# A change to a kernel

A Trainium2 kernel in Tile. Each change is traced through the code before it is run; then its result is given, and at the end why.

## The inputs

From the reference program:

~~~python
D_MODEL = 1024
BATCH = 1
SEQ = 512
DEPTH = 1
CHUNK = 64
N_META = 16
EPS = 1e-6
D_MIX = D_MODEL
M_HEADS = 4
M_HEAD_DIM = (D_MIX // 2) // M_HEADS
M_WIDTH = M_HEADS * M_HEAD_DIM
CONV_W = 4
F_HEADS = 8
F_HEAD_DIM = (D_MIX - M_WIDTH) // F_HEADS
F_WIDTH = F_HEADS * F_HEAD_DIM
Q_BLOCK = 128
PROJ_SIZES = (M_WIDTH, M_WIDTH, M_WIDTH, M_WIDTH, M_HEADS, M_HEADS, F_WIDTH, F_WIDTH, F_WIDTH, F_HEADS)
PROJ_DIM = 4 * M_WIDTH + 2 * M_HEADS + 3 * F_WIDTH + F_HEADS
PEER_HEADS = 8
N_KEYS = 128
N_EXPERTS = N_KEYS * N_KEYS
PEER_TOPK = 16
PEER_QDIM = 256
PEER_HALF = PEER_QDIM // 2
PEER_TOKEN_BLOCK = 128
D_FF = 2816
FOURIER_GROUPS = 8
FOURIER_GROUP_DIM = 64
D_FOURIER = FOURIER_GROUPS * FOURIER_GROUP_DIM
D_SCONV = 512
SCONV_WIDTH = 3
DN_HEADS = 4
DN_HEAD_DIM = 128
D_DN = DN_HEADS * DN_HEAD_DIM
DN_CONV_WIDTH = 3
N_BRANCH = 3
PROJ_SIZES_2 = (D_FOURIER, 3 * D_SCONV, 3 * D_DN, D_DN, 2 * DN_HEADS, 2 * DN_HEADS, N_BRANCH * D_MODEL)
def setup_inputs(seed=0):
    out = dict(first_inputs(seed))
    for name, value in second_inputs(seed + 1).items():
        if name != "x":
            out[name + "_2"] = value
    return out
def setup_inputs(seed=0):
    import zlib
    import numpy as np
    out = dict(_drawn_inputs(seed))
    spreads = {}
    factors = {'b_igate': 8.0,
     'm_out_norm': 4.64,
     'f_q_norm': 8.0,
     'f_k_norm': 8.0,
     'norm_ffn': 5.503,
     'dn_norm_2': 4.165}
    for name, (base, spread) in spreads.items():
        noise = np.random.default_rng([zlib.crc32(name.encode()), seed]).standard_normal(out[name].shape)
        drawn = base * np.exp(spread * noise) if base else spread * noise
        out[name] = __import__('jax').numpy.asarray(drawn.astype(out[name].dtype))
    for name, factor in factors.items():
        out[name] = (out[name] * factor).astype(out[name].dtype)
    return out
~~~

## The kernel

This version passes the check below. Parts that the changes do not touch are left out, as marked.

~~~python
from contextlib import ExitStack
from functools import partial
import numpy as np
import concourse.bass as bass
import concourse.tile as tile
from concourse import mybir
from concourse._compat import with_exitstack
import concourse._compat as _compat
def _quiet(msg, *args, **kwargs):
    pass
_compat.warn_once_per_call_stack = _quiet
_compat.log.warn_once_per_call_stack = _quiet
# ... lines 13 to 17 left out
FR = mybir.dt.float32r
# ... lines 19 to 23 left out
OP = mybir.AluOpType
AX = mybir.AxisListType
PSUM = bass.MemoryType.PSUM
DRAM = bass.MemoryType.DRAM
D = 1024
KD = 8
SEQ = 512
META = 16
T = SEQ + META
# ... lines 33 to 35 left out
def halves(n):
    return ((0, 0, n // 2), (1, n // 2, n // 2))
def cuts(n):
    return [(c, min(128, n - c)) for c in range(0, n, 128)]
ORDER = (0, 1, 2, 5, 3, 6, 4, 7)
# ... lines 41 to 44 left out
        self.tc, self.pin = tc, False
# ... lines 46 to 49 left out
    def transpose(self, *a, **k):
        return self._run(self.tc.nc.tensor.transpose(*a, **k))
class Kern:
    def __init__(self, ctx, tc, a, out):
# ... lines 54 to 58 left out
        self.ident = c.tile([128, 128], F32, name="ident")
# ... lines 60 to 65 left out
        self.wp = ctx.enter_context(tc.tile_pool(name="wp", bufs=1))
        self.hdram = ctx.enter_context(tc.tile_pool(name="hdram", bufs=1, space=DRAM))
        self.open_h()
    def xtiles(self, n):
        return [[self.xp.tile([128, n], FR, name="%s%d" % (p, k), tag="%s%d" % (p, k)) for k in range(KD)]
                for p in ("xh", "xl")]
    def open_h(self, load=None):
        self.hpool = ExitStack()
        p = self.hpool.enter_context(self.tc.tile_pool(name="hp", bufs=1, side="right", reuse_waits="tile"))
# ... lines 75 to 87 left out
    def col(self, name, j=0):
        o = COLS[name][0] + j
        return self.cols[:, o:o + 1]
    def unit(self, src, n=1024, low="v"):
        nc = self.nc
        raw = self.wp.tile([128, 1024], F32, name="wr", bufs=3)
        wh = self.wp.tile([128, 1024], FR, name="wh", bufs=4)
        wl = self.wp.tile([128, 1024], FR, name="wl", bufs=4)
        nc.sync.dma_start(raw[:, :n], src)
        e = nc.vector if low == "v" else nc.gpsimd
        for x in (nc.scalar.activation(wh[:, :n], raw[:, :n], AF.Copy),
                  e.tensor_tensor(wl[:, :n], raw[:, :n], wh[:, :n].bitcast(F32), op=OP.subtract)):
            if x.ins.engine in self.held:
                self.tc.add_manual_dep(x.ins, self.held[x.ins.engine], mybir.DependencyInfo(
                    mybir.DependencyClass.NoSync, mybir.DependencyReason.DATA), reason="behind the start of a layer")
        return wh, wl
    def hold(self, e):
        self.held[e] = next(i.name for i in reversed(self.nc.cur_bb.bb.instructions) if i.engine == e)
    def mm3(self, out, wh, wl, xh, xl, first, last):
        t = self.pe
        return [t.matmul(out, wh, xh, start=first, stop=False), t.matmul(out, wh, xl, start=False, stop=False),
                t.matmul(out, wl, xh, start=False, stop=last)]
    def lin(self, ps, w, x, halves, nk, first=True, last=True, k0=0, m=128):
        wh, wl = w
        xh, xl = x
# ... lines 113 to 120 left out
    def lins(self, jobs, x, order):
        t = self.pe
        def step(sweep, i, j, n, k):
            for ps, w, halves in jobs:
                m = w[i].shape[1] // KD
                for hb, c0, c in halves:
                    t.matmul(ps[hb][:, :c], w[i][:, k * m:k * m + m], x[j][k][:, c0:c0 + c],
                             start=sweep == 0 and n == 0, stop=sweep == 2 and n == KD - 1)
        return [partial(step, sweep, i, j, n, k) for sweep, (i, j) in enumerate(((0, 0), (1, 0), (0, 1)))
                for n, k in enumerate(order)]
# ... lines 131 to 141 left out
        for _ in range(3):
# ... lines 143 to 151 left out
    def spread(self, ps, col, n):
        self.pe.transpose(ps[:, :n], col.to_broadcast([n, 128]), self.ident[:n, :n])
    def sumsq(self, pool, tag, tiles, n):
        nc = self.nc
        accs = []
        for i, x in enumerate(tiles):
            sq = pool.tile([128, n], F32, name="sq", tag=tag)
            nc.scalar.activation(sq, x, AF.Square)
            if i < 2:
                accs.append(sq)
            else:
                j = i % 3 // 2
                (nc.vector, nc.gpsimd)[j].tensor_tensor(accs[j], accs[j], sq, op=OP.add)
        return accs
    def split(self, dst_h, dst_l, src, g=None, parts="hl"):
        nc = self.nc
        if "h" in parts:
            nc.scalar.activation(dst_h, src, AF.Copy, scale=1.0 if g is None else g)
        if "l" in parts:
            if g is None:
                nc.vector.tensor_tensor(dst_l, src, dst_h.bitcast(F32), op=OP.subtract)
            else:
                nc.vector.scalar_tensor_tensor(dst_l, src, g, dst_h.bitcast(F32), op0=OP.mult, op1=OP.subtract)
    def block1(self):
        nc, tc, a = self.nc, self.tc, self.a
        v, s, t, gp = nc.vector, nc.scalar, self.pe, nc.gpsimd
        with ExitStack() as ctx:
            pool = lambda n, b=1, **k: ctx.enter_context(tc.tile_pool(name=n, bufs=b, reuse_waits="tile", **k))
            B = pool("b1")
            W2 = pool("b1w", 2)
            WA = pool("b1wa", 5)
            WB = pool("b1wb", 6)
            mm = pool("b1mm", 2, space=PSUM)
            at = pool("b1at", 4, space=PSUM)
            two = lambda x: x.rearrange("p (a b) -> p a b", a=2)
# ... lines 187 to 193 left out
            ws = []
# ... lines 195 to 203 left out
            first = [mm.tile([128, 2, 512], F32, name="mm") for _ in range(2)]
            accs = self.sumsq(WA, "ta", [x[:, k] for k in range(KD)], T)
            r = self.norm_rows(B, at, "at", accs, STILES)
            R = B.tile([128, T], F32, name="R")
# ... lines 208 to 275 left out
                ps = mm.tile([128, 2, 512], F32, name="mm")
# ... lines 277 to 303 left out
            t.transpose(ps0[:16, :META], frv[:META, 0], self.ident[:META, :META])
            frh = WA.tile([16, T], FR, name="frh", tag="ta")
            frl = WA.tile([16, T], FR, name="frl", tag="ta")
            self.split(frh[:, META:], frl[:, META:], ps[:16])
            self.split(frh[:, :META], frl[:, :META], ps0[:16, :META])
            for i in range(4):
                for hb, c0, n in HALVES:
# ... lines 311 to 314 left out
                    v.scalar_tensor_tensor(kc, kc, self.col("f_k_norm"), ps[:, :n], op0=OP.mult, op1=OP.mult)
# ... lines 316 to 318 left out
                v.scalar_tensor_tensor(fq[:, i], fq[:, i], self.col("f_q_norm"), ps, op0=OP.mult, op1=OP.mult)
            def tm(u0, tiles, evac):
                us = [self.unit(a["w1t"][u0 + i]) for i in range(4)]
                for j in tiles:
                    c0, n = STILES[j]
                    ps = mm.tile([128, 2, 512], F32, name="mm")
                    for k in range(KD):
                        wh, wl = (w[:, (k % 2) * 512:(k % 2) * 512 + 512] for w in us[k // 2])
                        self.mm3(ps[:n, 0], xh[k][:, c0:c0 + n], xl[k][:, c0:c0 + n], wh, wl,
# ... lines 328 to 330 left out
            tm(0, range(5), lambda j, n, ps: s.activation(vf[:n, j], ps, AF.Copy, scale=r[:n, j:j + 1]))
            def fox(h):
                i, P = h // 2, slice(64 * (h % 2), 64 * (h % 2) + 64)
# ... lines 334 to 337 left out
                for j in range(1, 5):
                    c0 = STILES[j][0]
                    q = fq[P, i, c0 - META:c0 - META + 128]
                    p = WB.tile([128, T], F32, name="p", tag="tb")
# ... lines 342 to 360 left out
                    for jj in range(1, j + 1):
                        t.transpose(tp[:, 128 * jj - 128:128 * jj], p[:, STILES[jj][0]:STILES[jj][0] + 128], self.ident)
                    t.transpose(pm[:META, 128 * j - 128:128 * j], p[:, :META], self.ident)
# ... lines 364 to 366 left out
                    else:
                        s.activation(pT, tp[:, :128 * j], AF.Copy)
# ... lines 369 to 373 left out
                for j in range(4):
                    vs = slice(64 * h, 64 * h + 64)
# ... lines 376 to 383 left out
            mkk, mq = self.h[:, :4], self.h[:, 4:, :SEQ]
            for u in range(8):
# ... lines 386 to 388 left out
                v.tensor_tensor(two(z[:, 4:]), ps[:, :, :264], R2, op=OP.mult)
                isq, i = u >= 4, u % 4
                o0, n = (META, SEQ) if isq else (0, T)
                f = 4 * i if isq else 16 + 4 * i
                y = WA.tile([128, T], F32, name="cy", tag="ta")
                v.tensor_scalar(y[:, :n], z[:, 1 + o0:1 + o0 + n], self.col("conv_qk", f), None, op0=OP.mult)
                for w in range(1, 4):
                    v.scalar_tensor_tensor(y[:, :n], z[:, 1 + w + o0:1 + w + o0 + n], self.col("conv_qk", f + w),
# ... lines 397 to 400 left out
            tm(4, range(5), lambda j, n, ps: s.activation(
                vm[:n, j, :, :128], ps.rearrange("p (h d) -> p h d", h=4), AF.Copy, scale=r[:n, j:j + 1]))
            hss = B.tile([128, 4, 4], F32, name="hss")
            ym = B.tile([128, 4, 512], F32, name="ym", tag="fk")
            def mlstm(h):
# ... lines 406 to 408 left out
                bmr = WB.tile([128, 512], F32, name="bmr", tag="tb")
                s.activation(bmr, ps, AF.Copy)
                bmd = WB.tile([128, 4, 128], F32, name="bmd", tag="tb")
# ... lines 412 to 414 left out
                for j, (c0, n) in enumerate(STILES):
                    t0 = max(c0 - META, 0)
                    N = 512 - t0
                    S = at.tile([128, 512], F32, name="at")
                    t.matmul(S[:n, :N], mkk[:, h, c0:c0 + n], mq[:, h, t0:], start=True, stop=True)
                    e = WB.tile([128, 512], F32, name="e", tag="tb")
# ... lines 421 to 459 left out
            yh, yl = self.xtiles(SEQ)
            def out_of(y, f, k):
                ps = at.tile([128, 512], F32, name="at")
                for j in range(4):
                    t.transpose(ps[:, j * 128:(j + 1) * 128], y[:, j, 128 * f:128 * f + 128], self.ident)
                self.split(yh[k], yl[k], ps)
            for f in range(4):
                out_of(yf, f, 4 + f)
            hms = B.tile([128, 16], F32, name="hms")
            v.tensor_scalar(hms, hss.rearrange("p a b -> p (a b)"), 1.0 / 128, EPS, op0=OP.mult, op1=OP.add)
            hr = self.rsqrt(B, hms, 16, tag="hr")
            for h in range(4):
                for j in range(4):
                    yv = ym[:, j, 128 * h:128 * h + 128]
# ... lines 474 to 488 stand in the diff
        self.token_sums(ps, accs, tiles)
        nt = len(tiles)
        ms = pool.tile([128, nt], F32, name=name + "ms")
        full = [j for j in range(nt) if tiles[j][1] == 128]
        for j in range(nt):
            n = tiles[j][1]
            if n < 128:
                v.memset(ms[:, j:j + 1], 1.0)
                v.tensor_scalar(ms[:n, j:j + 1], ps[:n, j:j + 1], 1.0 / D, EPS, op0=OP.mult, op1=OP.add)
# ... lines 498 to 512 stand in the diff
            dram = ctx.enter_context(tc.tile_pool(name="pd", bufs=1, space=DRAM))
            GB = 4
            TG = 32
            Hd = [dram.tile([128, GB, NT], F32, name="hd%d" % i) for i in range(NA // GB)]
# ... lines 517 to 523 stand in the diff
            hd3 = Z.tile([128, 128], F32, name="hd3")
            rows = {n: a[n].rearrange("a b d -> (a b) d") for n in ("u", "v")}
            got = []
            done = [0]
            def own(after):
                n = len(got)
                e, sl = ("u", "v")[n // 128], n % 128
                got.append(Z.tile([128, D], F32, name="row", bufs=AHEAD + 2))
                ld = gp.indirect_dma_start(out=got[n], out_offset=None, in_=rows[e],
                                           in_offset=bass.IndirectOffsetOnAxis(ap=ids[:, sl:sl + 1], axis=0))
                behind(ld, after)
                if n >= AHEAD:
# ... lines 536 to 539 left out
            def use(after):
# ... lines 541 to 543 left out
                row = got[n]
                if e == "u":
                    x = v.tensor_tensor_reduce(row, row, xtok, 1.0, 0.0, OP.mult, OP.add, hd3[:, sl:sl + 1])
                    if sl == 127:
                        s.activation(hd3, hd3, AF.Gelu)
                        v.tensor_tensor(hd3, hd3, gate3, op=OP.mult)
                elif sl == 0:
                    x = v.tensor_scalar(xtok, row, hd3[:, 0:1], None, op0=OP.mult)
                else:
                    x = v.scalar_tensor_tensor(xtok, row, hd3[:, sl:sl + 1], xtok, op0=OP.mult, op1=OP.add)
                behind(x, after)
            with ExitStack() as c1:
                pool1 = lambda n, b=1, **k: c1.enter_context(tc.tile_pool(name=n, bufs=b, reuse_waits="tile", **k))
                Q = pool1("pq")
                Q2 = pool1("pq2", 2)
                QT = pool1("pqt", 4)
# ... lines 560 to 578 stand in the diff
                gp.iota(iota_a, pattern=[[1, 16], [0, 128]], base=0, channel_multiplier=0,
                        allow_small_or_imprecise_dtypes=True)
                iota_k = Q.tile([128, 128, 4], F16, name="iota_k")
                gp.iota(iota_k, pattern=[[1, 128], [0, 4]], base=0, channel_multiplier=0,
                        allow_small_or_imprecise_dtypes=True)
                val = [Q.tile([128, 16, 16], F32, name="val%d" % j) for j in range(4)]
                idx = [Q.tile([128, 16, 16], U32, name="idx%d" % j) for j in range(4)]
                def dense(w, n):
                    ps = hp.tile([128, 512], F32, name="hp")
                    for k in range(KD):
                        last = self.mm3(ps[:, :n], w[0][:, k * 128:k * 128 + 128], w[1][:, k * 128:k * 128 + 128],
                                        xh[k][:, :n], xl[k][:, :n], k == 0, k == KD - 1)
                        if k == 0:
                            run[:] = last[:1]
                    run.append(last[2])
                    return ps[:, :n]
# ... lines 595 to 598 left out
                        behind(first, tail[0])
                    tail[:] = [last]
                filled = [0]
                def fill(n):
                    for i in range(filled[0], min(filled[0] + n, NA)):
                        ps = dense(self.unit(a["uT"][i], low="p"), NT)
                        follow(*run)
                        g = QT.tile([128, 512], F32, name="gl", tag="t2")
                        s.activation(g[:, :NT], ps, AF.Gelu)
                        nc.scalar.dma_start(Hd[i // GB][:, i % GB], g[:, :NT])
                        filled[0] += 1
# ... lines 610 to 616 stand in the diff
                    for j in range(4):
                        t.matmul(ss[:, j * 128:j * 128 + 128], q[:, j * 128:j * 128 + 128], kt, start=True, stop=True)
                    sc = QT.tile([128, 4, 128], F32, name="sc", tag="t2")
                    s.activation(sc.rearrange("p a b -> p (a b)"), ss, AF.Copy)
                    for j in range(4):
                        row = sc[:, j]
                        v.max(val[j][:, u, 0:8], row)
                        v.max_index(idx[j][:, u, 0:8], val[j][:, u, 0:8], row)
                        rw = Q2.tile([128, 128], F32, name="rw")
                        v.match_replace(rw, val[j][:, u, 0:8], row, -3e38)
                        v.max(val[j][:, u, 8:16], rw)
                        v.max_index(idx[j][:, u, 8:16], val[j][:, u, 8:16], rw)
                def pick(j):
                    cand = QB.tile([128, 8, 16, 16], F32, name="cand", tag="big", bufs=1)
# ... lines 631 to 633 left out
                    for h in range(8):
                        gp.tensor_tensor(cand[:, h], vv[:, h, 0][:, :, None].to_broadcast([128, 16, 16]),
                                        vv[:, h, 1][:, None, :].to_broadcast([128, 16, 16]), op=OP.add)
                        row = cand[:, h].rearrange("p a b -> p (a b)")
                        v.max(top[:, h, 0:8], row)
                        v.max_index(pos[:, h, 0:8], top[:, h, 0:8], row)
                        rw = Q2.tile([128, 256], F32, name="rw2")
                        v.match_replace(rw, top[:, h, 0:8], row, -3e38)
# ... lines 642 to 664 left out
                    for c in range(2):
                        ep = QB.tile([128, 2, 16, 128], BF, name="ep", tag="big", bufs=1)
# ... lines 667 to 677 left out
                    ps = sp.tile([128, 512], F32, name="sp")
                    fill(PF if j else P0)
                    first = t.transpose(ps[:, 256:384], gate, self.ident)
                    for c in range(2):
                        last = t.transpose(ps[:, c * 128:c * 128 + 128], rowsT[:, c], self.ident)
# ... lines 683 to 691 left out
                def gates(j, slot, gt):
                    for part in range(128 // TG):
                        G = QG.tile([128, 128, TG], F32, name="G")
                        for t0 in range(0, TG, 8):
# ... lines 696 to 703 left out
                            last = v.tensor_tensor(oh[:, 3], oh[:, 1], b(gt[:, 1]), op=OP.mult)
                            n = 16 * j + o // 8
                            fill(IF * (n + 1) // 48 - IF * n // 48 + (n == 0))
                            for g in range(2):
                                ps = gpp.tile([128, 4, 128], F32, name="gpp")
# ... lines 709 to 711 left out
                                s.activation(G[:, :, t0 + 4 * g:t0 + 4 * g + 4], ps.rearrange("p t i -> p i t"),
                                             AF.Copy, scale=1.0 / 32768)
                            step = 16 * j + o // 8 + 1
                            while len(got) < EARLY * step // (16 * ND):
# ... lines 716 to 720 left out
                fill(NA)
            with ExitStack() as c2:
                pool2 = lambda n, b=1, **k: c2.enter_context(tc.tile_pool(name=n, bufs=b, reuse_waits="tile", **k))
                E = pool2("px", 1)
# ... lines 725 to 728 left out
                def group(i):
                    gi = i // GB
                    if gi not in groups:
                        g = E.tile([128, NT // TG, GB, TG], F32, name="gi", bufs=4)
# ... lines 733 to 735 left out
                        if i < NA:
                            hg = E.tile([128, GB, NT], F32, name="hg", bufs=2)
# ... lines 738 to 740 left out
                def hidden(i):
                    hd = (Z if i - NA < 4 else E).tile([128, NT], F32, name="hd", bufs=4)
                    s.activation(hd, dense(self.unit(a["uT"][i], low="p"), NT), AF.Gelu)
                    return hd
                def weigh(i, hd):
                    g, hg = group(i)
                    if i < NA:
                        hd = hg[:, i % GB]
                    hv = hd.rearrange("p (a b) -> p a b", b=TG)
                    last = v.tensor_tensor(hv, hv, g[:, :, i % GB], op=OP.mult)
                    wh = E.tile([128, NT], FR, name="eh", bufs=6)
                    wl = E.tile([128, NT], FR, name="el", bufs=6)
                    self.split(wh, wl, hd)
                    return wh, wl, last
                def apply(i, w, first, last):
                    wh, wl, _ = w
                    vh, vl = self.unit(a["v"][i], low="p" if i < NA else "v")
                    for j in range(ND):
                        c = slice(128 * j, 128 * j + 128)
                        for n, (p, q) in enumerate(((wh, vh), (wh, vl), (wl, vh))):
# ... lines 761 to 764 left out
                order = sorted(range(NB), key=lambda i: ((i + 0.5) / NA if i < NA else
                                                         (i - NA - LEAD + 0.5) / (NB - NA - LEAD)))
                hds = [hidden(i) for i in order[:LEAD]]
                DEEP = 3
                ws = []
                spent, total = 0, NB + NB - NA
                for n in range(NB + DEEP):
                    if n < NB:
                        if n >= LEAD:
                            hds.append(hidden(order[n]) if order[n] >= NA else None)
                        ws.append(weigh(order[n], hds[n]))
                        spent += order[n] >= NA
                    if n == NB // 2:
                        self.load_h(parked)
# ... lines 779 to 785 stand in the diff
                yt = []
                for j in range(ND):
                    y = Z.tile([128, D], F32, name="row", bufs=AHEAD + 2)
                    s.activation(y[:, :512], out[j][0], AF.Copy)
                    v.tensor_copy(y[:, 512:], out[j][1])
                    yt.append(y)
                for d in range(KD):
                    ps = hp.tile([128, 512], F32, name="hp")
                    for j, y in enumerate(yt + [xtok]):
                        t.transpose(ps[:, 128 * j:128 * j + 128], y[:, 128 * d:128 * d + 128], self.ident)
                    hx = self.h[:, d, META:]
                    v.tensor_tensor(hx, hx, ps, op=OP.add)
    def rep_rows(self, out, psum, tag, r, tiles, f=1.0):
        while tiles:
# ... lines 800 to 802 left out
            for j, (c, n) in enumerate(now):
                self.spread(ps[:, c - o:], r[:n, j:j + 1], n)
            e = now[-1][0] + now[-1][1]
            self.nc.scalar.activation(out[:, o:e], ps[:, :e - o], AF.Copy, scale=f)
            tiles, r = tiles[len(now):], r[:, len(now):]
    def pre(self, pool, small, psum, tag, gain, c0, jobs, carry):
        n = T - c0
        xh, xl = self.xtiles(n)
        R = pool.tile([128, n], F32, name="R")
        def split(sp, ks, parts="hl"):
            _, a, w = sp
            for k in ks:
                self.split(xh[k][:, a:a + w], xl[k][:, a:a + w], self.h[:, k, c0 + a:c0 + a + w],
                           self.col("norm_gains_2", gain * 8 + k), parts)
        def norm(sp):
            _, a, w = sp
            acc = self.sumsq(small, "t2", [self.h[:, k, c0 + a:c0 + a + w] for k in ORDER], w)
            r = self.norm_rows(pool, psum, tag, acc, cuts(w), "n%d" % a)
            yield
            self.rep_rows(R[:, a:a + w], psum, tag, r, cuts(w))
            yield
        def steps(spans):
            return self.lins([(ps, w, spans) for ps, w in jobs], (xh, xl), ORDER)
        def run(xs):
            for x in xs:
                x()
        if not carry:
            split((0, 0, n), ORDER)
            for _ in norm((0, 0, n)):
                pass
            run(steps(halves(n)))
            return xh, xl, R
        last, post = carry
        tails = post(psum, tag)
        one, two = halves(n)
        n1, n2 = norm(one), norm(two)
        s1, s2 = steps([one]), steps([two])
        self.pe.pin = True
        split(one, ORDER[:4])
        split(one, ORDER[4:], "h")
        run(s1[:3])
        next(tails)
        run(s1[3:13])
        next(tails)
        last.close()
        split(two, ORDER)
        split(one, ORDER[4:], "l")
        run(s1[13:18])
        self.hold(mybir.EngineType.Activation)
        next(n1)
        run(s1[18:20] + s2[:8] + s1[20:] + s2[8:14])
        next(n2)
        self.hold(mybir.EngineType.DVE)
        run(s2[14:])
        next(n1)
        next(n2)
        self.pe.pin = False
        return xh, xl, R
    def post(self, small, y, accs, f, c0, a, w, psum, tag):
        nc = self.nc
        r = self.norm_rows(small, psum, tag, accs, cuts(w))
        yield
        R = small.tile([128, w], F32, name="R2")
        self.rep_rows(R, psum, tag, r, cuts(w), f)
        for k in ORDER:
            e = nc.gpsimd if k in SIDE else nc.vector
            yk, hk = y[k][:, a:a + w], self.h[:, k, c0 + a:c0 + a + w]
            e.tensor_tensor(yk, yk, R, op=OP.mult)
            e.tensor_tensor(hk, hk, yk, op=OP.add)
        yield
    def open_carry(self):
        c = ExitStack()
        return c, c.enter_context(self.tc.tile_pool(name="cy", bufs=1, side="right", reuse_waits="tile"))
    def ffn(self, wi, wo, g0, c0, carry=None, out=False):
# ... lines 877 to 882 left out
        LATE = 2
        NK = 22
        with ExitStack() as ctx:
            pool = lambda n, b=1, **k: ctx.enter_context(tc.tile_pool(name=n, bufs=b, reuse_waits="tile", **k))
            B = pool("f")
            S = pool("fs", 3)
            mm = pool("fm", 3, space=PSUM)
            at = pool("fa", 2, space=PSUM)
            got = [mm.tile([128, 2, 512], F32, name="fm") for _ in range(3)]
            jobs = [([ps[:, 0], ps[:, 1]], self.unit(a[wi][u], low="p")) for ps, u in zip(got, (0, NK, 1))]
            xh, xl, R = self.pre(B, S, at, "fa", g0, c0, jobs, carry)
# ... lines 894 to 897 left out
            def hidden(u):
                if got:
                    return got.pop(0), 2
                ps = mm.tile([128, 2, 512], F32, name="fm")
                low = "p" if early and early.pop() else "v"
                self.lin(ps, self.unit(a[wi][u], low=low), (xh, xl), spans, KD)
                return ps, nb
            for m in range(NK):
# ... lines 906 to 908 left out
                u = S.tile([128, n], F32, name="u", tag="t2")
                v.tensor_tensor(cut(u, ka), pa[:, :ka, :n // ka], cut(R, ka), op=OP.mult)
                s.activation(u, u, AF.Silu)
                nc.gpsimd.tensor_tensor(u, u, R, op=OP.mult)
                v.tensor_tensor(cut(u, kb), pb[:, :kb, :n // kb], cut(u, kb), op=OP.mult)
                self.split(gh[m], gl[m], u)
            last, C = self.open_carry()
            y = [(self.xp if m in ORDER[4:] else C).tile([128, n], F32, name="y%d" % m, tag="xl%d" % m)
                 for m in range(KD)]
            acc = C.tile([128, n], F32, name="acc")
            def second(m, ps, spans):
                for k0 in range(0, NK, 8):
                    nk = min(8, NK - k0)
                    w = self.unit(a[wo][m][:, k0 * 128:(k0 + nk) * 128], nk * 128)
                    self.lin(ps, w, (gh, gl), spans, nk, first=k0 == 0, last=k0 + nk == NK, k0=k0)
                c = slice(spans[0][1], spans[-1][1] + spans[-1][2])
# ... lines 925 to 930 left out
                else:
                    sq = S.tile([128, n], F32, name="sq", tag="t2") if m else acc
                    s.activation(cut(sq), src, AF.Square)
                    if m:
                        v.tensor_tensor(acc[:, c], acc[:, c], sq[:, c], op=OP.add)
                s.activation(cut(y[m]), src, AF.Copy, scale=self.col("norm_gains_2", g0 * 8 + 8 + m))
                return sq
            for m in range(KD - LATE):
                second(m, mm.tile([128, 2, 512], F32, name="fm"), spans)
            late = [(m, mm.tile([128, 2, 512], F32, name="fm")) for m in range(KD - LATE, KD)]
            for span in halves(n):
                for m, ps in late:
                    sq = second(m, ps, (span,))
                _, a0, w = span
                post = partial(self.post, C, y, [acc[:, a0:a0 + w], sq], 0.5, c0, a0, w)
                if out or a0 == 0:
                    for _ in post(at, "fa"):
# ... lines 948 to 954 left out
    def mixer(self, carry):
        nc, tc, a = self.nc, self.tc, self.a
        v, s, t, gp = nc.vector, nc.scalar, self.pe, nc.gpsimd
        with ExitStack() as ctx:
            pool = lambda n, b=1, **k: ctx.enter_context(tc.tile_pool(name=n, bufs=b, reuse_waits="tile", **k))
            B = pool("m")
            S = pool("ms", 5)
            dram = ctx.enter_context(tc.tile_pool(name="md", bufs=1, space=DRAM))
            mm = pool("mm", 2, space=PSUM)
# ... lines 964 to 966 left out
                ps = mm.tile([128, 2, 512], F32, name="mm")
# ... lines 968 to 975 left out
            def branch(b, y, mg):
                yh, yl = y
                for m in range(KD):
                    sg = S.tile([128, 512], F32, name="sg", tag="t2")
                    nc.sync.dma_start(sg, sgd[:, 8 * b + m])
                    ps = mm.tile([128, 2, 512], F32, name="mm")
                    wh, wl = self.unit(a["w2b"][b * 8 + m], 512)
# ... lines 983 to 995 left out
            with ExitStack() as c2:
                pool2 = lambda n, b=1, **k: c2.enter_context(tc.tile_pool(name=n, bufs=b, reuse_waits="tile", **k))
                pg = [at.tile([128, 512], F32, name="mt") for _ in range(2)]
                first = [mm.tile([128, 2, 512], F32, name="mm") for _ in range(2)]
                ws = [self.unit(a["w2in"][u], low="p") for u in (16, 17)]
# ... lines 1001 to 1003 left out
                xh, xl, R = self.pre(B, S, at, "mt", 2, 0, jobs, carry)
# ... lines 1005 to 1013 left out
                ps = at.tile([128, 512], F32, name="mt")
# ... lines 1015 to 1052 left out
                ps = at.tile([128, 512], F32, name="mt")
# ... lines 1054 to 1077 left out
                pq = at.tile([128, 512], F32, name="mt")
                pqv = pq[:, :40].rearrange("p (j c) -> p j c", j=5)
                for u in range(12):
# ... lines 1081 to 1101 left out
                    else:
                        s.activation(y, y, AF.Silu)
                        pt = at.tile([128, 512], F32, name="mt")
                        for j in range(4):
                            t.transpose(pt[:, 128 * j:128 * j + 128], y[:, META + 128 * j:META + 128 * j + 128], self.ident)
                        pt0 = at.tile([128, 512], F32, name="mt")
# ... lines 1108 to 1119 left out
                    ps = at.tile([128, 512], F32, name="mt")
# ... lines 1121 to 1125 left out
                        p0 = at.tile([128, 512], F32, name="mt")
                        self.spread(p0, rqv[:META, 0, u:u + 1], META)
                        v.tensor_tensor(kf[:, h, :META], kf[:, h, :META], p0[:, :META], op=OP.mult)
                def late():
# ... lines 1130 to 1142 left out
                def prep(d, j):
# ... lines 1144 to 1149 left out
                    pt = lambda: h4(at.tile([128, 512], F32, name="mt"))
# ... lines 1151 to 1164 left out
                    E = nw("E", 1)
# ... lines 1166 to 1198 left out
                    while b < n:
                        half = lambda x, odd: x.rearrange("p h (g o b) -> p h g o b", o=2, b=b)[:, :, :, odd]
                        flat = lambda x: x.rearrange("p h (g b) -> p h g b", b=b)
# ... lines 1202 to 1224 left out
                    U = new("U", 2)
                    s.activation(U[P], pu[P], AF.Copy)
                    W = None
                    first = (d == 0 and j == 0) or (d == 1 and j == 4)
                    if not first:
                        pw = pt()
                        for h in range(4):
                            t.matmul(pw[:, h, :n], kb[P, h], V[:, h], start=True, stop=True)
                        W = new("W", 2)
                        s.activation(W[:, :, :n], pw[:, :, :n], AF.Copy)
                    return kd, at_, U, W
                state = [None, None]
                def step(d, j, kd, at_, U, W):
                    c0, n = STILES[j]
                    P = slice(0, n)
                    tq = slice(c0 - META, c0 - META + n)
                    pt = lambda: h4(at.tile([128, 512], F32, name="mt"))
                    Sm = state[d]
                    if Sm is not None:
                        p = pt()
                        for h in range(4):
                            t.matmul(p[P, h], W[:, h, :n], Sm[:, h], start=True, stop=True)
                        v.tensor_tensor(U[P], U[P], p[P], op=OP.subtract)
                    if j:
                        o = h4(oa[:, j - 1])
                        p = pt()
                        for h in range(4):
                            t.matmul(p[:, h], at_[:, h], U[:, h], start=True, stop=True)
                        if started[j]:
                            v.tensor_tensor(o, o, p, op=OP.add)
                        else:
                            s.activation(o, p, AF.Copy)
                        started[j] = True
                        if Sm is not None:
                            p = pt()
                            for h in range(4):
                                t.matmul(p[:, h], qf[:, h, tq], Sm[:, h], start=True, stop=True)
                            for h in range(4):
                                v.scalar_tensor_tensor(o[:, h], p[:, h], ex[:, j, 0, 4 * d + h:4 * d + h + 1], o[:, h],
                                                       op0=OP.mult, op1=OP.add)
                    if (d == 0 and j == 4) or (d == 1 and j == 1):
                        return
                    p = pt()
                    for h in range(4):
                        t.matmul(p[:, h], kd[P, h], U[P, h], start=True, stop=True)
                    Sn = Sm if Sm is not None else N.tile([128, 4, 128], F32, name="S%d" % d)
                    if Sm is None:
                        s.activation(Sn, p, AF.Copy)
                    else:
                        for h in range(4):
                            v.scalar_tensor_tensor(Sn[:, h], Sm[:, h], ex[:, j, 2, 4 * d + h:4 * d + h + 1], p[:, h],
                                                   op0=OP.mult, op1=OP.add)
                    state[d] = Sn
                step(0, 0, *prep(0, 0))
                for i in range(4):
                    x0 = prep(0, 1 + i)
                    x1 = prep(1, 4 - i)
                    step(0, 1 + i, *x0)
                    step(1, 4 - i, *x1)
                late()
# ... lines 1285 to 1294 left out
                for h in range(4):
                    ps = at.tile([128, 512], F32, name="mt")
                    for j in range(4):
                        t.transpose(ps[:, 128 * j:128 * j + 128], oa[:, j, 128 * h:128 * h + 128], self.ident)
                    z = S.tile([128, 512], F32, name="zz", tag="t2")
                    nc.sync.dma_start(z, zd[:, h])
                    v.scalar_tensor_tensor(z, ps, self.col("dn_norm_2"), z, op0=OP.mult, op1=OP.mult)
                    self.split(yh_d[:, h], yl_d[:, h], z)
# ... lines 1303 to 1305 left out
            with ExitStack() as c1:
                pool1 = lambda n, b=1, **k: c1.enter_context(tc.tile_pool(name=n, bufs=b, reuse_waits="tile", **k))
                F = pool1("ff")
# ... lines 1309 to 1311 left out
                yh = F.tile([128, 4, 512], FR, name="yh")
                yl = F.tile([128, 4, 512], FR, name="yl")
                uc = []
                for i in range(4):
                    ps = proj(i, FULL)
                    u = S.tile([128, T], F32, name="uf", tag="t2")
# ... lines 1318 to 1320 left out
                    self.split(uh, ul, u)
                    ch = F.tile([128, 5, 256], FR, name="ch", bufs=4)
                    cl = F.tile([128, 5, 256], FR, name="cl", bufs=4)
                    for j, (c0, n) in enumerate(STILES):
                        p2 = at.tile([128, 512], F32, name="mt")
                        self.mm3(p2[:n, :256], uh[:, c0:c0 + n], ul[:, c0:c0 + n], dft[:, 0], dft[:, 1], True, True)
                        self.split(ch[:n, j], cl[:n, j], p2[:n, :256])
                    uc.append((ch, cl))
                pss = [at.tile([128, 512], F32, name="mt") for _ in range(4)]
                for st, (j, cc) in enumerate([(j, cc) for j in range(5) for cc in range(2)]):
                    n = STILES[j][1]
                    dl = F2.tile([128, 2, 512], FR, name="dl", bufs=3)
                    gp.dma_start(dl[:n], a["c_dftl"][st, :n])
                    for q in range(4):
                        ch, cl = uc[q]
                        f = slice(128 * cc, 128 * cc + 128)
                        self.mm3(pss[q], ch[:n, j, f], cl[:n, j, f], dl[:n, 0], dl[:n, 1], st == 0, st == 9)
                for q in range(4):
                    self.split(yh[:, q], yl[:, q], pss[q])
                branch(0, (yh, yl), mg)
                yh = F.tile([128, 4, 512], FR, name="yh")
                yl = F.tile([128, 4, 512], FR, name="yl")
                for i in range(4):
                    pc = proj(8 + i, FULL)
                    c = S.tile([128, T], F32, name="c", tag="t2")
# ... lines 1346 to 1352 left out
                    y = S.tile([128, 512], F32, name="y", tag="t2")
                    w = lambda q: self.col("sconv_w_2", 3 * i + q)
# ... lines 1355 to 1360 left out
                    self.split(yh[:, i], yl[:, i], y)
                branch(1, (yh, yl), mg)
            mx = pool("mx")
            X = [[mx.tile([128, 512], FR, name="m%s%d" % (p, k)) for k in range(KD)] for p in "hl"]
            for k in range(KD):
                self.split(X[0][k], X[1][k], mg[k])
# ... lines 1367 to 1369 left out
            acc = C.tile([128, 512], F32, name="acc")
            LATE = 4
            def last(m, a0, w):
                ps = mm.tile([128, 2, 512], F32, name="mm")
                self.lin(ps, self.unit(a["w2o"][m]), X, ((0, a0, w),), KD)
                c = slice(a0, a0 + w)
                sq = C.tile([128, w], F32, name="sq") if m == KD - 1 else S.tile([128, w], F32, name="sq", tag="t2")
                s.activation(sq if m else acc, ps[:, 0, :w], AF.Square)
                if 0 < m < KD - 1:
                    v.tensor_tensor(acc[:, c], acc[:, c], sq, op=OP.add)
                s.activation(y[m][:, c], ps[:, 0, :w], AF.Copy, scale=self.col("norm_gains_2", 24 + m))
                return sq
            for m in range(KD - LATE):
                last(m, 0, SEQ)
            for _, a0, w in halves(SEQ):
                for m in range(KD - LATE, KD):
                    sq = last(m, a0, w)
                post = partial(self.post, C, y, [acc[:, a0:a0 + w], sq], 1.0, META, a0, w)
                if a0 == 0:
                    for _ in post(at, "mt"):
                        pass
        return end, post
    def block2(self):
        for k in range(KD):
            self.nc.sync.dma_start(self.h[:, k, :META], self.a["meta2"][:, k])
        carry = self.ffn("w2a_i", "w2a_o", 0, 0)
        carry = self.mixer(carry)
        self.ffn("w2b_i", "w2b_o", 4, META, carry, out=True)
    def store(self):
        for k in range(KD):
            self.nc.sync.dma_start(self.out[:, k], self.h[:, k, META:])
        self.hpool.close()
# ... lines 1402 to 1410 stand in the diff
    else:
        K.store()
COLS = {}
def _cols(parts):
    out, o = [], 0
    for name, arr in parts:
        n, p = arr.shape
        COLS[name] = (o, n)
        o += n
        out.append(np.pad(arr, ((0, 0), (0, 128 - p))).T)
    return np.ascontiguousarray(np.concatenate(out, axis=1))
# ... lines 1422 to 1427 left out
def layout(i):
# ... lines 1429 to 1432 left out
    A["xT"] = np.ascontiguousarray(xx.T.reshape(8, 128, T).transpose(1, 0, 2))
# ... lines 1434 to 1436 left out
    A["w1g"] = np.ascontiguousarray(np.concatenate([c(2052, 4), c(3592, 8), np.zeros((D, 20), f), c(2048, 4)], axis=1)
                                    .reshape(8, 128, 36).transpose(1, 0, 2)).reshape(128, 288)
    A["w1t"] = np.concatenate([_wide(c(3080, 512)), _wide(c(1024, 512)), _wide(c(1536, 512))])
    A["wo1"] = _units(g["w_out"][0])
    A["m_out_norm"] = g["m_out_norm"][0]
    A["pq"] = _units(g["peer_query"][0])
# ... lines 1443 to 1473 left out
    for j, (c0, n) in enumerate(STILES):
# ... lines 1475 to 1480 left out
    big = lambda keep, x: np.where(keep, f(0), f(x))
# ... lines 1482 to 1490 left out
    cols = [
# ... lines 1492 to 1496 left out
        ("norm_ffn", g["norm_ffn"][0].reshape(8, 128)),
# ... lines 1498 to 1515 left out
def kernel(**inputs):
# ... lines 1517 to 1524 left out
    out = nc.dram_tensor("out_0_dram", (128, KD, SEQ), F32, kind="ExternalOutput").ap()
# ... lines 1526 to 1528 left out
    got = np.asarray(r.results[0]["out_0_dram"])
    return np.ascontiguousarray(got.transpose(1, 0, 2).reshape(D, SEQ).T)[None]
~~~

## The check

Each version is built for the chip and then run in the instruction-level simulator with its race detector on. The run must end, and the outputs must be finite and agree with the reference within bounds. A version can fail by a data race, a semaphore race, a deadlock, NaN or inf, wrong values, a read of memory that it has not written, or a refusal by the build. The simulator fills memory that was never written with NaN and refuses most reads of bytes that still belong to an earlier tile. Tile gives a tile its slot at its first write; tiles of one tag take their slots in the order in which the code first writes them, while other ready work may be reordered; a deadlock over slots is found when the kernel is built. The race detector takes semaphore waits and drains, with what follows from them, as order. Queue order serves between TensorE's matmuls and transposes, except in the row-tile case below; on another engine it does not order a compute instruction's write after an earlier compute instruction's read, whatever the distance. It also counts as data races, when nothing orders them, two engines on one PSUM bank and 32-partition quadrant, reads included; two matmuls from different row tiles of one tiling mode into one bank and quadrant; and two Pool instructions in which different Q7 cores both read or both write the same 16 partitions, the cores being counted from each operand's start partition. A wait on an engine's compute instruction covers its earlier compute instructions. Most reads of SBUF or PSUM bytes last written under another tensor's name are refused, padding included.

## Change 1, to the kernel above

~~~diff
--- before.py
+++ after.py
@@ -474,15 +474,7 @@
                     v.scalar_tensor_tensor(yv, yv, hr[:, 4 * j + h:4 * j + h + 1], og[:, j, 128 * h:128 * h + 128],
                                            op0=OP.mult, op1=OP.mult)
                 out_of(ym, h, h)
-            for mt in range(KD):
-                ps = mm.tile([128, 2, 512], F32, name="mm")
-                xr = WB.tile([128, 512], F32, name="xr", tag="tb")
-                nc.sync.dma_start(xr, a["xT"][:, mt, META:])
-                wh, wl = self.unit(a["wo1"][mt])
-                for n_, k in enumerate([4, 5, 6, 7, 0, 1, 2, 3]):
-                    self.mm3(ps[:, 0], wh[:, k * 128:k * 128 + 128], wl[:, k * 128:k * 128 + 128],
-                             yh[k], yl[k], n_ == 0, n_ == 7)
-                v.tensor_tensor(self.h[:, mt, META:], xr, ps[:, 0], op=OP.add)
+        return yh, yl
     def norm_rows(self, pool, ps_pool, ps_tag, accs, tiles, name="n"):
         v = self.nc.vector
         ps = ps_pool.tile([128, 512], F32, name=ps_tag)
@@ -498,15 +490,16 @@
         f = slice(full[0], full[-1] + 1)
         v.tensor_scalar(ms[:, f], ps[:, f], 1.0 / D, EPS, op0=OP.mult, op1=OP.add)
         return self.rsqrt(pool, ms, nt, tag=name + "r")
-    def peer(self):
+    def peer(self, y):
         nc, tc, a = self.nc, self.tc, self.a
         v, s, t, gp = nc.vector, nc.scalar, self.pe, nc.gpsimd
         NB = 128
         ND = 3
         NT = 128 * ND
-        NA = 60
+        NA = 64
         P0, PF, IF = 13, 0, 48
-        EARLY = 32
+        EARLY = 40
+        REST = 8
         AHEAD = 4
         with ExitStack() as ctx:
             pool = lambda n, b=1, **k: ctx.enter_context(tc.tile_pool(name=n, bufs=b, reuse_waits="tile", **k))
@@ -517,7 +510,6 @@
             Gd = dram.tile([NT // TG, 128, 128, TG], F32, name="gd")
             Z = pool("pz")
             hp = pool("peh", 2, space=PSUM)
-            xh, xl = self.xtiles(SEQ)
             xtok = Z.tile([128, D], F32, name="xtok")
             ids = Z.tile([128, 128], I32, name="ids")
             gate3 = Z.tile([128, 128], F32, name="gate3")
@@ -560,19 +552,94 @@
                 QB = pool1("pqb", 2)
                 sp = pool1("psp", 2, space=PSUM)
                 gpp = pool1("pgp", 4, space=PSUM)
-                acc = self.sumsq(QT, "t2", [self.h[:, k, META:] for k in range(KD)], 512)
-                r = self.norm_rows(Q, sp, "sp", acc, cuts(SEQ))
-                ps = sp.tile([128, 512], F32, name="sp")
-                for j in range(4):
-                    self.spread(ps[:, j * 128:], r[:, j:j + 1], 128)
-                for k in range(KD):
-                    xn = QT.tile([128, 512], F32, name="pxn", tag="t2")
-                    v.scalar_tensor_tensor(xn, self.h[:, k, META:], self.col("norm_ffn", k), ps,
+                flat = lambda x: x.rearrange("p a b -> p (a b)")
+                one, two = halves(SEQ)
+                FEAT = (4, 5, 6, 7, 0, 1, 2, 3)
+                def project(mt, w, sp_, ks=FEAT):
+                    ps = wps[mt]
+                    c = slice(sp_[1], sp_[1] + sp_[2])
+                    def step(k):
+                        self.mm3(ps[:, :sp_[2]], w[0][:, k * 128:k * 128 + 128], w[1][:, k * 128:k * 128 + 128],
+                                 y[0][k][:, c], y[1][k][:, c], k == FEAT[0], k == FEAT[-1])
+                    return [partial(step, k) for k in FEAT]
+                def add(mt, sp_):
+                    v.tensor_tensor(self.h[:, mt, META + sp_[1]:META + sp_[1] + sp_[2]],
+                                    xr[mt][:, sp_[1]:sp_[1] + sp_[2]], wps[mt][:, :sp_[2]], op=OP.add)
+                def norm(sp_):
+                    c = slice(META + sp_[1], META + sp_[1] + sp_[2])
+                    acc = self.sumsq(QT, "t2", [self.h[:, k, c] for k in range(KD)], sp_[2])
+                    r = self.norm_rows(Q, sp, "sp", acc, cuts(sp_[2]), "n%d" % sp_[1])
+                    yield
+                    ps = sp.tile([128, 512], F32, name="sp")
+                    for j in range(2):
+                        self.spread(ps[:, j * 128:], r[:, j:j + 1], 128)
+                    yield ps
+                def scaled(k, sp_, R, xn=None):
+                    xn = QT.tile([128, 256], F32, name="pxn", tag="t2") if xn is None else xn
+                    c = slice(sp_[1], sp_[1] + sp_[2])
+                    v.scalar_tensor_tensor(xn, self.h[:, k, META:][:, c], self.col("norm_ffn", k), R[:, :256],
                                            op0=OP.mult, op1=OP.mult)
-                    self.split(xh[k], xl[k], xn)
-                    pt = gpp.tile([128, 4, 128], F32, name="gpp")
-                    t.transpose(pt[:, 0], xn[:, NT:], self.ident)
-                    s.activation(xtok[:, 128 * k:128 * k + 128], pt[:, 0], AF.Copy)
+                    self.split(xh[k][:, c], xl[k][:, c], xn)
+                def query(u, sp_):
+                    c = slice(sp_[1], sp_[1] + sp_[2])
+                    for x in self.lins([([pq[u][:, c]], pw[u], ((0, sp_[1], sp_[2]),))], (xh, xl), FEAT):
+                        x()
+                wps, xr = {}, {}
+                LATE = 3
+                for mt in range(KD):
+                    xr[mt] = Z.tile([128, D], F32, name="row", bufs=AHEAD + 2)
+                    nc.sync.dma_start(xr[mt][:, :SEQ], a["xT"][:, mt, META:])
+                    w = self.unit(a["wo1"][mt])
+                    if mt < KD - LATE:
+                        wps[mt] = hp.tile([128, 512], F32, name="hp")
+                        for x in project(mt, w, (0, 0, SEQ)):
+                            x()
+                        add(mt, (0, 0, SEQ))
+                    else:
+                        wps[mt] = flat(gpp.tile([128, 4, 128], F32, name="gpp"))
+                        for x in project(mt, w, one):
+                            x()
+                        add(mt, one)
+                        wps[mt] = w
+                late = range(KD - LATE, KD)
+                ws = {mt: wps[mt] for mt in late}
+                for mt in late:
+                    wps[mt] = flat(gpp.tile([128, 4, 128], F32, name="gpp"))
+                steps = [x for xs in zip(*[project(mt, ws[mt], two) for mt in late]) for x in xs]
+                n1, n2 = norm(one), norm(two)
+                self.pe.pin = True
+                for x in steps[:8]:
+                    x()
+                next(n1)
+                for x in steps[8:15]:
+                    x()
+                R = next(n1)
+                for x in steps[15:]:
+                    x()
+                xh, xl = self.xtiles(SEQ)
+                for k in FEAT:
+                    scaled(k, one, R)
+                for mt in late:
+                    add(mt, two)
+                pw = [self.unit(a["pq"][u], low="p") for u in range(4)]
+                pq = [flat(gpp.tile([128, 4, 128], F32, name="gpp")) for u in range(4)]
+                query(0, one)
+                next(n2)
+                query(1, one)
+                query(2, one)
+                R = next(n2)
+                query(3, one)
+                keep = [Z.tile([128, 4, 256], F32, name="row", bufs=AHEAD + 2) for _ in range(2)]
+                for k in FEAT:
+                    scaled(k, two, R, keep[k // 4][:, k % 4])
+                query(0, two)
+                for k in FEAT:
+                    pt = hp.tile([128, 512], F32, name="hp")
+                    t.transpose(pt[:, :128], keep[k // 4][:, k % 4, 128:], self.ident)
+                    s.activation(xtok[:, 128 * k:128 * k + 128], pt[:, :128], AF.Copy)
+                for u in range(1, 4):
+                    query(u, two)
+                self.pe.pin = False
                 parked = self.park_h()
                 QG = pool1("pqg", 2)
                 iota_a = Q.tile([128, 16, 128], BF, name="iota_a")
@@ -610,7 +677,7 @@
                 for u in range(16):
                     kt = Q2.tile([128, 128], F32, name="keys")
                     nc.sync.dma_start(kt, a["keysT"][:, u])
-                    ps = dense(self.unit(a["pq"][u], low="p"), SEQ)
+                    ps = pq[u] if u < 4 else dense(self.unit(a["pq"][u], low="p"), SEQ)
                     q = QT.tile([128, 512], F32, name="q", tag="t2")
                     s.activation(q, ps, AF.Copy)
                     ss = sp.tile([128, 512], F32, name="sp")
@@ -779,7 +846,7 @@
                     if n >= DEEP:
                         apply(order[n - DEEP], ws[n - DEEP], n == DEEP, n == NB + DEEP - 1)
                         spent += 1
-                    while len(got) < EARLY + (256 - EARLY) * spent // total:
+                    while len(got) < EARLY + (256 - EARLY) * max(0, spent - REST) // (total - REST):
                         own(ws[-1][2])
                 while done[0] < 256:
                     use(ws[-1][2])
@@ -1402,9 +1469,9 @@
 @with_exitstack
 def tile_kernel(ctx: ExitStack, tc: tile.TileContext, a, out, stop=99):
     K = Kern(ctx, tc, a, out)
-    K.block1()
+    y = K.block1()
     if stop >= 2:
-        K.peer()
+        K.peer(y)
     if stop >= 3:
         K.block2()
         K.hpool.close()
~~~

### Trace

1. Hunks in order.
 - block1 loses its eight output projections (`mm` PSUM, `WB` tag "tb") and returns `yh, yl`.
 - `peer(self, y)`: NA 60 to 64, EARLY 32 to 40, REST = 8.
 - The early `self.xtiles(SEQ)` is removed and made later.
 - New head of peer: `project`, `add`, `norm`, `scaled`, `query`. They touch `hp` (2 banks), `gpp` (4), `sp` (2), Z tag "row" (6 slots), QT "t2" (4), tags xh*/xl*, `wh`/`wl` (4 each), `self.h`, `xtok`, and a pinned PE stretch.
 - Search loop: `ps = pq[u] if u < 4 else dense(...)`.
 - Row quota: `max(0, spent - REST) // (total - REST)`.
 - Caller: `K.peer(y)`.

2. Lifetime of y. `yh, yl` come from `self.xtiles(SEQ)`, allocated from `self.xp`, not from a block1 pool, so closing block1 leaves them alive. Could the new `xh, xl` of the same tags overwrite them? `self.xtiles` is now called after `for x in steps[15:]`, the last reader of y. The first write is `self.split(xh[k][:, c], ...)` in `scaled`, traced later still. The slot release depends on every accessor of y, all traced by then, so even with one slot per tag the write waits for the projections and no cycle forms.

3. Projection, mt = 0. xr[0] is row slot 0, with its first 512 floats written by DMA. `project` gives 8 steps of 3 matmuls, start at k=4 and stop at k=3, into an hp bank. `add` writes h[:, 0, 16:528] from xr[:, 0:512] and ps[:, :512]. For mt = 4 the hp slot is 0 again, after `add(2)`. For mt = 5 a gpp tile takes columns 0..255 of tokens 0..255, and `add` writes h columns 16..271. `wps[mt] = w` then stores the unit, and `ws` copies it before `wps[mt]` becomes a fresh gpp tile. Each partial captured its own `ps` when `project` was called, so no step goes to a tuple.

4. Slots. gpp: tiles 1-3 serve the first halves, 4-6 the second halves (5 and 6 reuse the slots of 1 and 2, already read by `add`). pq[0] takes the slot of 3; pq[1..3] take those of 4-6, which need `add(mt, two)`, traced before any `query`. Row: xr[6] and xr[7] reuse slots 0 and 1 after add(0), add(1). The two `keep` tiles take slots 2 and 3, their readers finished. FEAT starts at 4, so keep[1] is written first; that only chooses which of the pair gets which free slot. A [128, 4, 256] tile is 4096 bytes, like [128, 1024].

5. Weights. Units 5, 6 and 7 stay live, three of four slots. pw[0] can take the slot of unit 4; pw[1..3] wait for the last steps, traced earlier. All four pw have had their last read by the end of `query(3, two)`, before the u = 4 unit. Does the pin turn this into a cycle? The pin's body is left out. If it keeps PE in traced order, each PE instruction needs only work traced before it, so the traced order satisfies everyone.

6. Steps: 3 x 8 = 24, run as 0-7, 8-14, 15-23. The zip interleaves three open groups, each in its own gpp bank, so one group's start flag clears no other's bits. Norm matmuls between them go to `sp`.

7. norm(one). `next(n1)` reads h columns 16..271; mt 0-4 were added whole and 5-7 through `add(mt, one)`. `sumsq` takes t2 tiles, two of them kept until `token_sums`, the other two rotating. `cuts(256)` is two tiles of 128, so `full` = [0, 1] and r has two columns. `spread` writes ps[:, 0:128] and ps[:, 128:256], and `scaled` reads R[:, :256] only, so no unwritten column is read. VectorE has a single PSUM tensor there. norm(two) starts after `add(mt, two)`, so h columns 272..527 are ready. sp alternates: sums, R, sums, R; the second R waits for the `scaled(one)` reads.

8. Queries. `self.lins([([pq[u][:, c]], pw[u], ((0, sp_[1], sp_[2]),))]` gives ps[0][:, :256] and m = 1024 // 8 = 128, and moves x[j][k][:, 0:256] or [:, 256:512]. Its sweeps are wh·xh, wl·xh, wh·xl. Does the second half's start flag hurt the first half in the same bank? The Trainium skill's PSUM page says that the flag clears bits over the bank and leaves data. The first-half group of each u has ended and receives no further add, so its sums stay. For u=0 the second half comes after `scaled(two)`. All 512 columns exist when `s.activation(q, ps, AF.Copy)` reads them.

9. xtok. The two-half spans tokens 256..511; `keep[k // 4][:, k % 4, 128:]` is tokens 384..511, the old `xn[:, NT:]` with NT = 384. Eight transposes rotate through two hp banks, each read over [:, :128] by ScalarE into xtok[:, 128k:]. The eight blocks fill all 1024 columns. `split` for k reads the same keep slice and nothing overwrites it before the transposes.

10. Names. `y` is rebound near the end of peer inside `for j in range(ND)`, and `project` closes over y; every project step ran long before. `xh`/`xl` are bound before `scaled`, `query` or `dense` is called. The `return yh, yl` sits after the with block. `self.pe.pin = False` precedes `park_h`.

11. NA = 64. Hd has 16 buffers of 4, indices 0..63. Fill: 13 at P0, then 48 + 1 across the gates is 62, and `fill(NA)` makes the last 2. `group(i)` uses i // 4, with 64 on a group boundary. Order keys: i = 64.. up to LEAD have negative keys as before; LEAD's value is left out. Each stream still walks its groups in order, so few of the four `gi` slots are live together.

12. Quota. total = 128 + 64 = 192, spent ends at 64 + 128 = 192. Start: max(0, ·) = 0, giving 40. Middle: spent 100 gives 40 + 216·92//184 = 148. End: 40 + 216·184//184 = 256. In the gates, step 48 gives 40·48//48 = 40, all u rows, with xtok and ids earlier. Every row is gathered.

13. Space and removed waits. `n0`/`n256` statistics add a few small columns to Q; the total cannot be formed. The row slots replace WB's xr inside an existing tag. `self.h` is one tile, so its reads by mlstm as mkk/mq still precede `add`'s writes through tile tracking. The operands of the FR matmuls that this change adds come through `unit` and `split`; GpSimd receives no PSUM operand.

14. Weighing: the riskiest new access is the write of the new xh/xl over y's slots, closed by the slot release, which depends on every accessor of y. Next is the restart in the pq banks, closed by complete first-half groups. What remains is the unseen pin body and the unseen SBUF margin. The forecast is a pass.

Verdict before the run: it passes the check (chance of passing: 86 in 100).

### Result

The version passed the check.

## Why change 1 passed

A near version read memory that it had not written, or went out of bounds:

~~~text
RuntimeError: Attempt to read data for sbuf tensor xh0_3326 (id: 416) accessed memory that's potentially conflicting with
  - xh0_2799 (line 70, id: 346)
~~~

From that version to this one:

~~~diff
--- before.py
+++ after.py
@@ -575,11 +575,10 @@
                         self.spread(ps[:, j * 128:], r[:, j:j + 1], 128)
                     yield ps
-                def scaled(k, sp_, R):
-                    xn = QT.tile([128, 256], F32, name="pxn", tag="t2")
+                def scaled(k, sp_, R, xn=None):
+                    xn = QT.tile([128, 256], F32, name="pxn", tag="t2") if xn is None else xn
                     c = slice(sp_[1], sp_[1] + sp_[2])
                     v.scalar_tensor_tensor(xn, self.h[:, k, META:][:, c], self.col("norm_ffn", k), R[:, :256],
                                            op0=OP.mult, op1=OP.mult)
                     self.split(xh[k][:, c], xl[k][:, c], xn)
-                    return xn
                 def query(u, sp_):
                     c = slice(sp_[1], sp_[1] + sp_[2])
@@ -616,9 +615,9 @@
                     x()
                 R = next(n1)
+                for x in steps[15:]:
+                    x()
                 xh, xl = self.xtiles(SEQ)
                 for k in FEAT:
                     scaled(k, one, R)
-                for x in steps[15:]:
-                    x()
                 for mt in late:
                     add(mt, two)
@@ -631,11 +630,12 @@
                 R = next(n2)
                 query(3, one)
+                keep = [Z.tile([128, 4, 256], F32, name="row", bufs=AHEAD + 2) for _ in range(2)]
                 for k in FEAT:
-                    xn = scaled(k, two, R)
+                    scaled(k, two, R, keep[k // 4][:, k % 4])
+                query(0, two)
+                for k in FEAT:
                     pt = hp.tile([128, 512], F32, name="hp")
-                    t.transpose(pt[:, :128], xn[:, 128:], self.ident)
+                    t.transpose(pt[:, :128], keep[k // 4][:, k % 4, 128:], self.ident)
                     s.activation(xtok[:, 128 * k:128 * k + 128], pt[:, :128], AF.Copy)
-                    if k == FEAT[3]:
-                        query(0, two)
                 for u in range(1, 4):
                     query(u, two)
~~~

The easiest place to break was the reuse of the tags `xh0`..`xl7`. `block1` now returns `yh, yl`, allocated by `self.xtiles(SEQ)`, and `peer`, whose projection steps read `y`, allocates `xh, xl` under the same tags. In this version `for x in steps[15:]:` stands before `xh, xl = self.xtiles(SEQ)` and the `scaled(k, one, R)` loop, so every read of `y[0][k][:, c]` and `y[1][k][:, c]` is traced before the first write of the new tiles, and that write can wait for all of them.

The near version ran `scaled(k, one, R)` first and `steps[15:]` after it. Its message says that a read of `xh0_3326` touched memory potentially conflicting with `xh0_2799`: two tiles of the tag `xh0`, likely the new `xh[0]` and the old `yh[0]`. In that version `query(0, two)` read the new tiles when only four of the eight `scaled(k, two, ...)`, those for k = 4 to 7, had been traced; the message does not print which instruction made the refused read. The deciding rule, that most reads of bytes that still belong to an earlier tile are refused, comes from the check's text and this message.

The same edit also moves the second half's `xn` into `keep`, under tag "row", and moves `query(0, two)` behind all eight `scaled(k, two, ...)`, so that it no longer reads columns of `xh` before they are written.

On a chip. No chip run of this version is shown, and a pass in the simulator leaves that open.

The trace in hindsight. The forecast was right. Step 2 found that `scaled` is traced after `steps[15:]`, the last reader of y, and step 14 named this as the riskiest access. Step 4 holds where it says "The two `keep` tiles take slots 2 and 3": the eight `xr` tiles use slots 0 to 5 and then 0 and 1, and by first write `keep[1]` comes first, so in rotation it takes 2 and `keep[0]` takes 3; both slots' readers are traced earlier. Step 5 rested on the left-out pin body, and step 13 on a space total that could not be formed; the pass settles both for the build and the simulator. Step 11 left LEAD open, which the pass also settles there.

To carry over. When a tensor is kept alive past its block and a later one takes the same tags, check that every part of the new tile is written, in traced order, before the first read of that part.
